# A change to a kernel

A Trainium2 kernel in Tile for eight cores. Each change is traced through the code before it is run; then its result is given, and at the end why.

## The inputs

From the reference program:

~~~python
D_MODEL = 1024
BATCH = 1
SEQ = 1024
DEPTH = 1
CTX_LEN = 256
GRID_W = 64
A_CHUNK = 2 * GRID_W
A_WIDTH = D_MODEL
A_GROUPS = 8
A_GROUP_DIM = A_WIDTH // A_GROUPS
GLA_HEADS = 4
GLA_DK = D_MODEL // 2
GLA_DV = D_MODEL
GLA_HEAD_K = GLA_DK // GLA_HEADS
GLA_HEAD_V = GLA_DV // GLA_HEADS
GLA_GATE_RANK = 16
GLA_TAU = 16.0
GLA_CHUNK = 64
N_EXPERTS = 16
N_EXPERT_GROUPS = 4
EXPERTS_PER_GROUP = N_EXPERTS // N_EXPERT_GROUPS
TOP_K = 2
D_EXPERT = 3 * D_MODEL // 2
MOE_BLOCK = 128
EPS = 1e-6
IN_SIZES = (2 * A_WIDTH, GLA_DK, GLA_DK, GLA_DV, GLA_DV, GLA_GATE_RANK, GLA_GATE_RANK, 2 * D_MODEL)
IN_COLS = sum(IN_SIZES)
kernel_name = "hybrid_gmlp_gla_moe_diffusion_block"
_drawn_inputs = setup_float32
def setup_float32(seed: int = 0) -> dict:
    key = jax.random.key(0)
    ks = iter(jax.random.split(key, 32))
    nrm = lambda shape, std: jax.random.normal(next(ks), shape, jnp.float32) * std
    L = DEPTH
    return {
        "x": nrm((BATCH, SEQ, D_MODEL), 1.0),
        "c": nrm((BATCH, D_MODEL), 1.0),
        "ctx": nrm((BATCH, CTX_LEN, D_MODEL), 1.0),
        "c_ctx": nrm((D_MODEL,), 1.0),
        "w_mod": nrm((L, D_MODEL, 6 * D_MODEL), 0.5 * D_MODEL ** -0.5),
        "b_mod": nrm((L, 6 * D_MODEL), 0.01),
        "g_norm1": 1.0 + nrm((L, D_MODEL), 0.01),
        "g_norm2": 1.0 + nrm((L, D_MODEL), 0.01),
        "w_in": nrm((L, D_MODEL, IN_COLS), D_MODEL ** -0.5),
        "w_gate2": nrm((L, 2, GLA_GATE_RANK, GLA_DK), GLA_GATE_RANK ** -0.5),
        "b_gate2": nrm((L, 2, GLA_DK), 0.1),
        "gla_norm_g": 1.0 + nrm((L, GLA_DV), 0.01),
        "sgu_ln_g": 1.0 + nrm((L, A_WIDTH), 0.01),
        "sgu_ln_b": nrm((L, A_WIDTH), 0.01),
        "sgu_w": nrm((L, A_GROUPS, A_CHUNK, A_CHUNK), A_CHUNK ** -0.5),
        "sgu_b": 1.0 + nrm((L, A_GROUPS, A_CHUNK), 0.01),
        "w_branch_a": nrm((L, A_WIDTH, D_MODEL), A_WIDTH ** -0.5),
        "w_branch_b": nrm((L, GLA_DV, D_MODEL), GLA_DV ** -0.5),
        "b_branch": nrm((L, 2 * D_MODEL), 0.01),
        "w_out": nrm((L, D_MODEL, D_MODEL), D_MODEL ** -0.5),
        "w_router": nrm((D_MODEL, N_EXPERTS), D_MODEL ** -0.5),
        "b_router": nrm((N_EXPERTS,), 0.01),
        "w_exp_gate": nrm((L, N_EXPERTS, D_MODEL, D_EXPERT), D_MODEL ** -0.5),
        "w_exp_up": nrm((L, N_EXPERTS, D_MODEL, D_EXPERT), D_MODEL ** -0.5),
        "w_exp_down": nrm((L, N_EXPERTS, D_EXPERT, D_MODEL), D_EXPERT ** -0.5),
        "g_final": 1.0 + nrm((D_MODEL,), 0.01),
    }
def setup_float32(seed=0):
    import zlib
    import numpy as np
    out = dict(_drawn_inputs(seed))
    spreads = {}
    factors = {'ctx': 3.81,
     'c_ctx': 5.384,
     'g_norm1': 5.775,
     'g_norm2': 18.203,
     'b_gate2': 4.632,
     'gla_norm_g': 99.708,
     'sgu_ln_g': 94.17,
     'sgu_ln_b': 92.332,
     'sgu_b': 64.0,
     'b_branch': 28.855,
     'b_router': 33.769,
     'g_final': 168.021}
    for name, (base, spread) in spreads.items():
        noise = np.random.default_rng([zlib.crc32(name.encode()), seed]).standard_normal(out[name].shape)
        drawn = base * np.exp(spread * noise) if base else spread * noise
        out[name] = __import__('jax').numpy.asarray(drawn.astype(out[name].dtype))
    for name, factor in factors.items():
        out[name] = (out[name] * factor).astype(out[name].dtype)
    return out
def setup_inputs():
    return {k: jnp.asarray(v).astype(jnp.bfloat16) for k, v in setup_float32(0).items()}
~~~

## The kernel

This version passes the check below. Parts that the changes do not touch are left out, as marked.

~~~python
import math
from concourse import mybir
import concourse.bass as bass
from concourse.kernels.custom_comms.mesh import (
    tile_mesh_allgather_device,
    tile_mesh_alltoall_device,
)
BF = mybir.dt.bfloat16
F32 = mybir.dt.float32
I32 = mybir.dt.int32
U32 = mybir.dt.uint32
ALU = mybir.AluOpType
ACTF = mybir.ActivationFunctionType
AXL = mybir.AxisListType
AX = ("core_a", "core_b", "hbm")
RG = [list(range(8))]
EPS = 1e-6
CAP = 192
OV = 64
K = 1024
def input_shard_spec():
    return {
        "x": (None, AX, None),
        "ctx": (None, AX, None),
        "gla_norm_g": (None, AX),
        "w_exp_gate": (None, AX, None, None),
        "w_exp_up": (None, AX, None, None),
        "w_exp_down": (None, AX, None, None),
    }
def kernel(tc, ins, outs):
    nc = tc.nc
    V, S, G, T, SY = nc.vector, nc.scalar, nc.gpsimd, nc.tensor, nc.sync
# ... lines 33 to 35 left out
    dp = tc.tile_pool(name="dram", bufs=1, space=bass.MemoryType.DRAM)
    with sp as sp, bp as bp, pp as pp, dp as dp:
        cnt = [0]
        def small(shape, dt=F32, name=None):
            cnt[0] += 1
            return sp.tile(shape, dt, name=name or f"sm{cnt[0]}")
        def big(shape, dt, off, name):
            return bp.tile(shape, dt, offset=int(off * K), name=name)
        def ps(shape, dt=F32):
            cnt[0] += 1
            return pp.tile(shape, dt, name=f"ps{cnt[0]}", tag="ps")
        def rsqrt(out, src, eps=EPS, steps=3):
            shp = [src.shape[0], src.shape[1]]
            v, t = small(shp), small(shp)
            V.tensor_scalar(v[:], src, eps, None, op0=ALU.add)
            yi = out.bitcast(I32)
            V.tensor_scalar(yi, v[:].bitcast(I32), 1, None, op0=ALU.logical_shift_right)
            V.tensor_scalar(yi, yi, -1.0, float(0x5F3759DF), op0=ALU.mult, op1=ALU.add)
            V.tensor_scalar(v[:], v[:], -0.5, None, op0=ALU.mult)
            for _ in range(steps):
                V.tensor_tensor(t[:], out, out, op=ALU.mult)
                V.tensor_tensor(t[:], t[:], v[:], op=ALU.mult)
                V.scalar_tensor_tensor(out, t[:], 1.5, out, op0=ALU.add, op1=ALU.mult)
        def ag(out, in_, stream=None):
            tile_mesh_allgather_device(tc, out, in_, "R p f -> S p R f", replica_groups=RG, stream=stream)
        def split(hi, lo, src):
            S.copy(hi, src)
            V.tensor_tensor(lo, src, hi, op=ALU.subtract)
        def acc(out, pairs, first=True, last=True):
            n = len(pairs)
            for i, (l, r) in enumerate(pairs):
                T.matmul(out, lhsT=l, rhs=r, start=(first and i == 0), stop=(last and i == n - 1))
        order_sp = tc.manual_schedule(engines={mybir.EngineType.SP})
        order_sp.__enter__()
        pid = SY.partition_id()
        hd = pid // 2
        cvec = small([128, 2, 8], BF)
        SY.dma_start(out=cvec[:, 0], in_=ins["c"][0].rearrange("(p k) -> p k", k=8))
        SY.dma_start(out=cvec[:, 1], in_=ins["c_ctx"].rearrange("(p k) -> p k", k=8))
        rows = small([64, 128], BF)
        SY.dma_start(out=rows[24:30], in_=ins["b_mod"][0].rearrange("(s q) -> s q", q=1024)[:, bass.ds(pid * 128, 128)])
        S.dma_start(out=rows[0:8], in_=ins["g_norm1"][0].rearrange("(r p) -> r p", p=128))
        wmod = big([128, 6, 8, 128], BF, 118, "wmod")
        wm = ins["w_mod"][0].rearrange("(p k) f -> p k f", k=8)
        xt = big([128, 1024], BF, 130, "xt")
        ct = big([32, 1024], BF, 132, "ct")
        for m in (1, 0):
            SY.dma_start(out=wmod[:, m], in_=wm[:, :, bass.ds(pid * 128 + 1024 * m, 128)])
        S.dma_start(out=xt[:], in_=ins["x"][0])
        S.dma_start(out=ct[:], in_=ins["ctx"][0])
        S.dma_start(out=rows[8:16], in_=ins["g_norm2"][0].rearrange("(r p) -> r p", p=128))
        S.dma_start(out=rows[16:24], in_=ins["g_final"].rearrange("(r p) -> r p", p=128))
        S.dma_start(out=rows[32:33], in_=ins["gla_norm_g"][0].rearrange("(r p) -> r p", p=128))
        SY.dma_start(out=rows[30:31], in_=ins["b_branch"][:, bass.ds(pid * 128, 128)])
        SY.dma_start(out=rows[31:32], in_=ins["b_branch"][:, bass.ds(pid * 128 + 1024, 128)])
        SY.dma_start(out=rows[33:35], in_=ins["b_gate2"][0, :, bass.ds(hd * 128, 128)])
        wi = ins["w_in"][0].rearrange("(k p) f -> p k f", p=128)
        wlr = small([128, 8, 32], BF, "wlr")
        SY.dma_start(out=wlr[:], in_=wi[:, :, 5120:5152])
        winK = big([128, 8, 128], BF, 166, "winK")
        winVV = big([128, 2, 8, 128], BF, 168, "winVV")
# ... lines 97 to 99 left out
        def wcols(dst, c0):
            SY.dma_start(out=dst, in_=wi[:, :, bass.ds(c0, 128)])
        wcols(winK[:], hd * 128 + 2560)
        wcols(winVV[:, 0], pid * 128 + 3072)
        def load_mod2():
            for m in range(2, 6):
                SY.dma_start(out=wmod[:, m], in_=wm[:, :, bass.ds(pid * 128 + 1024 * m, 128)])
        wg2 = small([64, 2, 128], BF)
        V.memset(wg2[:], 0.0)
        for d in range(2):
            for a in range(2):
                SY.dma_start(out=wg2[32 * a + 16 * d : 32 * a + 16 * d + 16, d], in_=ins["w_gate2"][0, d, :, bass.ds(hd * 128, 128)])
        ones = small([128, 128], BF, "ones")
        G.memset(ones[:], 1.0)
        ident = small([128, 128], BF, "ident")
        G.affine_select(out=ident[:], in_=ones[:], pattern=[[1, 128]], compare_op=ALU.is_equal, fill=0.0, base=0, channel_multiplier=-1)
# ... lines 116 to 120 left out
        G.affine_select(out=mask[:, 0], in_=ones[:], pattern=[[1, 128]], compare_op=ALU.is_ge, fill=0.0, base=0, channel_multiplier=-1)
        G.memset(mask[0:64, 0, 64:128], 0.0)
        G.affine_select(out=mask[:, 1], in_=ones[:], pattern=[[-1, 128]], compare_op=ALU.is_ge, fill=0.0, base=0, channel_multiplier=1)
        G.memset(mask[64:128, 1, 0:64], 0.0)
        tri = small([128, 128], BF, "tri")
        G.affine_select(out=tri[:], in_=ones[:], pattern=[[1, 128]], compare_op=ALU.is_ge, fill=0.0, base=-1, channel_multiplier=-1)
# ... lines 127 to 166 left out
        def modpart(m0, m1):
            n = m1 - m0
            pm = ps([128, n, 4])
            for m in range(m0, m1):
                for k in range(8):
                    T.matmul(pm[:, m - m0], lhsT=wmod[:, m, k], rhs=sc[:, k], start=(k == 0), stop=(k == 7))
            mine = small([128, n, 2], F32)
            V.tensor_tensor(mine[:], pm[:, :, 0:2], vec[:, 24 + m0 : 24 + m1].unsqueeze(2).broadcast_to([128, n, 2]), op=ALU.add)
            V.tensor_tensor(mine[:], mine[:], pm[:, :, 2:4], op=ALU.add)
            mv_ = small([128, 8, n, 2], F32)
            ag(mv_[:].rearrange("p r a b -> p r (a b)"), mine[:].rearrange("p a b -> p (a b)"))
            return mv_
        mod1 = modpart(0, 2)
        xT = small([128, 8, 128], BF, "xT")
# ... lines 181 to 183 left out
        own = ((xt, 128, 0), (ct, 32, 1))
        for (src, n, col) in own:
            S.activation(junk[:n], src[:], ACTF.Square, accum_out=ss[:n, col : col + 1])
        V.tensor_scalar(ss[:], ss[:], 1.0 / 1024, None, op0=ALU.mult)
        rr = small([128, 2])
        rsqrt(rr[:], ss[:])
        xr = []
        for (src, n, col) in own:
            dg = big([n, 128], F32, 138 + 0.5 * col, f"dg{col}")
            V.tensor_scalar(dg[:], ident_f[:n], rr[:n, col : col + 1], None, op0=ALU.mult)
            pt = ps([128, 8, n], BF)
            for k in range(8):
                T.transpose(pt[:, k], src[:, k * 128 : (k + 1) * 128], ident[:n, :n])
            xsb = xT if col == 0 else big([128, 8, n], BF, 139, "xTc")
            S.copy(xsb[:], pt[:])
            prb = ps([128, n])
            T.matmul(prb[:], lhsT=ones_f[:n], rhs=dg[:, :n], start=True, stop=True)
            xr_ = big([128, 8, n], F32, 142 + 4 * col, f"xr{col}")
            V.tensor_tensor(xr_[:], xsb[:], prb[:].unsqueeze(1).broadcast_to([128, 8, n]), op=ALU.mult)
            xr.append(xr_)
        A = small([128, 8, 2])
        V.scalar_tensor_tensor(
            A[:], mod1[:, :, 1], 1.0, vec[:, 0:8].unsqueeze(2).broadcast_to([128, 8, 2]), op0=ALU.add, op1=ALU.mult
        )
        hsx = big([128, 2, 8, 128], BF, 176, "hsx")
        hsc = big([128, 8, 2, 32], BF, 172, "hsc")
        h32 = big([128, 8, 128], F32, 147, "h32")
        c32 = big([128, 8, 32], F32, 151, "c32")
        hx_hi = big([128, 8, 8, 128], BF, 0, "hx_hi")
        hx_lo = big([128, 8, 8, 128], BF, 16, "hx_lo")
        hcx = big([128, 8, 8, 2, 32], BF, 32, "hcx")
        hT = [hx_hi, hx_lo]
        V.tensor_tensor(c32[:], xr[1][:], A[:, :, 1:2].broadcast_to([128, 8, 32]), op=ALU.mult)
        V.tensor_tensor(c32[:], c32[:], mod1[:, :, 0, 1:2].broadcast_to([128, 8, 32]), op=ALU.add)
        V.tensor_copy(hsc[:, :, 0], c32[:])
        V.tensor_tensor(hsc[:, :, 1], c32[:], hsc[:, :, 0], op=ALU.subtract)
        ag(hcx[:].rearrange("p r k a t -> p r (k a t)"), hsc[:].rearrange("p k a t -> p (k a t)"), stream="c")
        for k in range(8):
            if k < 6:
                S.activation(hsx[:, 0, k], xr[0][:, k], ACTF.Identity, scale=A[:, k, 0:1], bias=mod1[:, k, 0, 0:1])
            else:
                V.tensor_scalar(hsx[:, 0, k], xr[0][:, k], A[:, k, 0:1], mod1[:, k, 0, 0:1], op0=ALU.mult, op1=ALU.add)
        ag(hx_hi[:].rearrange("p r k t -> p r (k t)"), hsx[:, 0].rearrange("p k t -> p (k t)"), stream="b")
        for k in range(8):
            V.tensor_scalar(h32[:, k], xr[0][:, k], A[:, k, 0:1], mod1[:, k, 0, 0:1], op0=ALU.mult, op1=ALU.add)
        V.tensor_tensor(hsx[:, 1], h32[:], hsx[:, 0], op=ALU.subtract)
        KA = [(k, a) for k in range(8) for a in range(2)]
        plr = ps([32, 160])
        acc(plr[:, 0:128], [(wlr[:, k], hsx[:, a, k]) for k, a in KA])
        acc(plr[:, 128:160], [(wlr[:, k], hsc[:, k, a]) for k, a in KA])
        lro = small([64, 160], BF, "lro")
        V.tensor_copy(lro[0:32], plr[:])
        V.tensor_tensor(lro[32:64], plr[:], lro[0:32], op=ALU.subtract)
        lrA = big([64, 8, 160], BF, 158, "lrA")
        ag(lrA[:], lro[:], stream="d")
        ag(hx_lo[:].rearrange("p r k t -> p r (k t)"), hsx[:, 1].rearrange("p k t -> p (k t)"), stream="b")
        C_U, C_R, C_GB, C_GA = winU, winB2[:, 0], winB2[:, 1], winB2[:, 2]
        wcols(winQ[:], hd * 128 + 2048)
# ... lines 242 to 245 left out
        load_mod2()
        def wload(nm, off):
            w = big([128, 8, 1024], BF, off, nm)
            for j in range(4):
                SY.dma_start(
                    out=w[:, 2 * j : 2 * j + 2],
                    in_=ins[nm][0].rearrange("(k p) f -> p k f", p=128)[:, 2 * j : 2 * j + 2],
                )
            return w
        def eload(nm_, e, off):
            n = 12 if nm_ == "w_exp_down" else 8
            w = big([128, n, 12288 // n], BF, off, f"{nm_}{e}")
            src = ins[nm_][0, e].rearrange("(k p) f -> p k f", p=128)
            for j in range(0, n, 2):
                SY.dma_start(out=w[:, j : j + 2], in_=src[:, j : j + 2])
            return w
        sgw = big([128, 8, 128], BF, 102, "sgw")
        SY.dma_start(out=sgw[:], in_=ins["sgu_w"][0].rearrange("g t s -> t g s"))
        wab = [wload("w_branch_a", 142)]
        sgb = small([1, 8, 128], BF, "sgb")
        SY.dma_start(out=sgb[:], in_=ins["sgu_b"][0:1])
        lng = big([128, 1024], BF, 114, "lng")
        SY.dma_start(out=lng[:], in_=ins["sgu_ln_g"].broadcast_to([128, 1024]))
        lnb = big([128, 1024], BF, 116, "lnb")
        SY.dma_start(out=lnb[:], in_=ins["sgu_ln_b"].broadcast_to([128, 1024]))
        wr = small([128, 8, 16], BF, "wr")
        SY.dma_start(out=wr[:], in_=ins["w_router"].rearrange("(k p) e -> p k e", p=128))
        br = small([1, 16], BF, "br")
        SY.dma_start(out=br[:], in_=ins["b_router"].rearrange("(a e) -> a e", a=1))
        gate0 = eload("w_exp_gate", 0, 118)
        qT = big([128, 1024], F32, 60, "qT")
        kT = big([128, 1280], F32, 64, "kT")
        v = big([128, 10, 128], F32, 69, "v")
        sndA = big([128, 8, 256], F32, 40, "sndA")
        sndB = big([128, 8, 384], F32, 48, "sndB")
        hTc = big([128, 8, 2, 8, 32], BF, 182, "hTc")
        def half(a, h, k):
            return hT[a][:, 4 * h : 4 * h + 4, k]
        for a2 in range(2):
            V.tensor_copy(hTc[:, :, a2].rearrange("p k r t -> p r k t"), hcx[:, :, :, a2])
        pkc = ps([128, 256])
        acc(pkc[:], [(winK[:, k], hTc[:, k, a2].rearrange("p r t -> p (r t)")) for k, a2 in KA])
        S.copy(kT[:, 0:256], pkc[:])
        for j in range(2):
            p = ps([128, 128])
            acc(p[:], [(hTc[:, k, a, 4 * j : 4 * j + 4].rearrange("p r t -> p (r t)"), winVV[:, 0, k]) for k, a in KA])
            S.copy(v[:, j], p[:])
        pkq = [ps([128, 512]) for _ in range(4)]
        for a in range(2):
            for i, p in enumerate(pkq):
                pass
                acc(p[:], [((winK, winQ)[i // 2][:, k], half(a, i % 2, k)) for k in range(8)], first=(a == 0), last=(a == 1))
        for i, p in enumerate(pkq):
            if i < 2:
                S.copy(kT[:, 256 + 512 * i : 768 + 512 * i], p[:])
            else:
                V.tensor_copy(qT[:, 512 * (i - 2) : 512 * (i - 2) + 512], p[:])
        qb = small([128, 1], F32, "qb")
# ... lines 304 to 306 left out
        for d in range(2):
            bg = vec[:, 33 + d : 34 + d]
            for j, (t0, n) in enumerate(((0, 256), (256, 512), (768, 512))):
                p = ps([128, 512])
                rhs = lrA[:, :, 128:160] if j == 0 else lrA[:, 4 * j - 4 : 4 * j, 0:128]
                T.matmul(p[:, :n], lhsT=wg2[:, d], rhs=rhs, start=True, stop=True)
                S.activation(a0[:, d, t0 : t0 + n], p[:, :n], ACTF.Abs, bias=bg)
                V.tensor_scalar(zm[:, d, t0 : t0 + n], p[:, :n], bg, 0.0, op0=ALU.add, op1=ALU.min)
        S.activation(a0[:], a0[:], ACTF.Exp, scale=-1.0)
        for d in range(2):
            S.activation(a0[:, d], a0[:, d], ACTF.Ln, bias=1.0)
        b = big([128, 2, 1280], F32, 74, "b")
        for d in range(2):
            V.tensor_tensor(zm[:, d], zm[:, d], a0[:, d], op=ALU.subtract)
            if d == 0:
                V.tensor_tensor_scan(b[:, d], rmask[:], zm[:, d], 0.0, op0=ALU.mult, op1=ALU.add)
            else:
                V.tensor_tensor_scan(b[:, d, ::-1], rmask[:], zm[:, d, ::-1], 0.0, op0=ALU.mult, op1=ALU.add)
        dl = small([128, 2, 20], F32, "dl")
        qi = big([128, 2, 1024], F32, 94, "qi")
        ki = big([128, 2, 1280], F32, 102, "ki")
        ks = big([128, 2, 1280], F32, 84, "ks")
        for d in range(2):
            last = 63 if d == 0 else 0
            S.activation(dl[:, d], b[:, d].rearrange("p (n c) -> p n c", c=64)[:, :, last], ACTF.Exp, scale=1.0 / 16)
            S.activation(ki[:, d], b[:, d], ACTF.Exp, scale=-1.0 / 16)
            S.activation(qi[:, d], b[:, d, 256:], ACTF.Exp, scale=1.0 / 16, bias=qb[:])
            V.tensor_tensor(ki[:, d], kT[:], ki[:, d], op=ALU.mult)
            V.tensor_tensor(qi[:, d], qT[:], qi[:, d], op=ALU.mult)
            G.tensor_tensor(
                ks[:, d].rearrange("p (n c) -> p n c", c=64),
                ki[:, d].rearrange("p (n c) -> p n c", c=64),
                dl[:, d].unsqueeze(2).broadcast_to([128, 20, 64]),
                op=ALU.mult,
            )
        for r in range(8):
            p = ps([128, 256])
            acc(p[:], [(hT[a][:, r, k], winVV[:, :, k]) for k, a in KA])
            V.tensor_copy(v[:, 2 + r], p[:, 0:128])
            S.copy(sndA[:, r, 0:128], p[:, 128:256])
        S.activation(sndA[:, :, 0:128], sndA[:, :, 0:128], ACTF.Gelu_apprx_tanh)
        def cproj(c0, h):
            p = ps([128, 512])
            acc(p[:], [(c0[:, k], half(a, h, k)) for k, a in KA])
            return p
        hb = small([128, 3], F32, "hb")
        V.tensor_scalar(hb[:], vec[:, 30:33], 0.5, None, op0=ALU.mult)
        def gate(gi, c0, h):
            p = cproj(c0, h)
            S.activation(
                sndB[:, 4 * h : 4 * h + 4, 128 * gi : 128 + 128 * gi],
                p[:].rearrange("p (r t) -> p r t", t=128),
                ACTF.Tanh,
                scale=0.5,
                bias=hb[:, gi : gi + 1],
            )
        def rproj(h):
            p = cproj(C_R, h)
            tr = big([128, 512], F32, 32 + 2 * h, f"tr{h}")
            S.activation(tr[:], p[:], ACTF.Tanh, scale=0.5)
            V.scalar_tensor_tensor(tr[:], tr[:], 1.0, p[:], op0=ALU.add, op1=ALU.mult)
            V.tensor_scalar(
                sndB[:, 4 * h : 4 * h + 4, 256:384], tr[:].rearrange("p (r t) -> p r t", t=128), hb[:, 2:3], None, op0=ALU.mult
            )
        mod2 = modpart(2, 6)
        def md(seg, k):
            return mod2[:, k, seg - 2, 0:1]
        wrf = small([128, 8, 16], F32)
        V.tensor_copy(wrf[:], wr[:])
# ... lines 376 to 384 left out
        for h in range(2):
            p = cproj(C_U, h)
            S.activation(sndA[:, 4 * h : 4 * h + 4, 128:256], p[:].rearrange("p (r t) -> p r t", t=128), ACTF.Gelu_apprx_tanh)
        rcvA = big([128, 8, 256], F32, 158, "rcvA")
        tile_mesh_alltoall_device(tc, rcvA[:], sndA[:], replica_groups=RG, stream="b")
        pw = ps([128, 8, 128], BF)
        for g in range(8):
            T.transpose(pw[:, g], sgw[:, g], ident[:])
        sgT = big([128, 8, 128], BF, 112, "sgT")
        S.copy(sgT[:], pw[:])
        ksT = big([128, 2, 10, 128], F32, 74, "ksT")
        for d in range(2):
            for (j0, n) in ((0, 4), (4, 4), (8, 2)):
                p = ps([128, 4, 128])
                for i in range(n):
                    T.transpose(p[:, i], ks[:, d, 128 * (j0 + i) : 128 * (j0 + i) + 128], ident_f[:])
                S.copy(ksT[:, d, j0 : j0 + n], p[:, :n])
        att = big([128, 2, 8, 128], F32, 60, "att")
        for d in range(2):
            for j in range(2):
# ... lines 405 to 412 left out
        def state(d, i):
            return st[d][:, i - 1] if i < 4 else Sb[d][:, order[d][i] - 4]
        def steps(g):
            for d in range(2):
                kvp = [ps([128, 2, 128]) for _ in range(2)]
                todo = range(4 * g, min(4 * g + 4, 19))
                for i in todo:
                    c = order[d][i]
                    pr = slice(64 * (c % 2), 64 * (c % 2) + 64)
                    T.matmul(kvp[c % 2][:, i % 4 // 2], lhsT=ksT[pr, d, c // 2], rhs=v[pr, c // 2], start=True, stop=True)
                for i in todo:
                    c = order[d][i]
                    kv = kvp[c % 2][:, i % 4 // 2]
                    if i == 0:
                        V.tensor_copy(state(d, 1), kv)
                    else:
                        V.scalar_tensor_tensor(state(d, i + 1), state(d, i), dl[:, d, c : c + 1], kv, op0=ALU.mult, op1=ALU.add)
        steps(0)
# ... lines 431 to 437 left out
        steps(4)
        gate(0, C_GA, 0)
        vgt = rcvA[:, :, 0:128]
        bst = small([128, 2, 6])
# ... lines 442 to 456 left out
        for j in range(2):
            p = ps([128, 4, 128])
            for i in range(4):
                r = 4 * j + i
                T.matmul(p[:, i], lhsT=v[:, 2 + r], rhs=att[:, 0, r], start=True, stop=False)
                for d in range(2):
                    for hh in range(2):
                        c = 2 * r + hh
                        T.matmul(
                            p[:, i, 64 * hh : 64 * hh + 64],
                            lhsT=Sb[d][:, c],
                            rhs=qi[:, d, 64 * c : 64 * c + 64],
                            start=False,
                            stop=False,
                            skip_group_check=True,
                        )
                T.matmul(p[:, i], lhsT=v[:, 2 + r], rhs=att[:, 1, r], start=False, stop=True)
            S.copy(osnd[:, 4 * j : 4 * j + 4], p[:])
        orc = big([128, 8, 128], F32, 78, "orc")
        tile_mesh_alltoall_device(tc, orc[:], osnd[:], replica_groups=RG, stream="c")
        AT = big([128, 2, 8, 128], BF, 36, "AT")
        for j in range(2):
            jj = slice(4 * j, 4 * j + 4)
            p = ps([128, 4, 128])
            for i in range(4):
                g = 4 * j + i
                acc(p[:, i], [(vnh[:, 0, g], sgT[:, g]), (vnh[:, 1, g], sgT[:, g]), (ones[0:1, :], sgb[:, g])])
            u = rcvA[:, jj, 128:256]
            V.tensor_tensor(u, p[:], u, op=ALU.mult)
            split(AT[:, 0, jj], AT[:, 1, jj], u)
        gate(0, C_GA, 1)
        rcvB = big([128, 8, 384], F32, 0, "rcvB")
        tile_mesh_alltoall_device(tc, rcvB[:], sndB[:], replica_groups=RG, stream="b")
        GA_, GB_, SR_ = slice(0, 128), slice(128, 256), slice(256, 384)
        wab.append(wload("w_branch_b", 44))
        wab.append(wload("w_out", 20))
        down0 = eload("w_exp_down", 0, 166)
        osq = big([128, 8, 128], F32, 64, "osq")
        S.activation(osq[:], orc[:], ACTF.Square)
        po = ps([128, 4])
        for h in range(4):
            acc(po[:, h : h + 1], [(osq[:, 2 * h + j], o256[:]) for j in range(2)])
        ro = small([128, 4])
        rsqrt(ro[:], po[:])
        dgo = big([128, 4, 128], F32, 72, "dgo")
        for h in range(4):
            V.tensor_scalar(dgo[:, h], ident_f[:], ro[:, h : h + 1], None, op0=ALU.mult)
        def lin(w, src, j):
            p = ps([128, 4, 128])
            for i in range(4):
                d = 4 * j + i
                acc(p[:, i], [(w[:, k, 128 * d : 128 * d + 128], src[:, a, k]) for k, a in KA])
            return p
        gat = big([128, 8, 128], F32, 60, "gat")
        ya = [lin(wab[0], AT, 0)]
        prb = ps([128, 4, 128])
        T.matmul(prb[:], lhsT=ones_f[:], rhs=dgo[:], start=True, stop=True)
        ya.append(lin(wab[0], AT, 1))
        BT32 = big([128, 8, 128], F32, 68, "BT32")
        V.tensor_tensor(BT32[:], orc[:], rcvB[:, :, SR_], op=ALU.mult)
        for j in range(2):
            V.tensor_tensor(BT32[:, j::2], BT32[:, j::2], prb[:], op=ALU.mult)
        BT = big([128, 2, 8, 128], BF, 82, "BT")
        split(BT[:, 0], BT[:, 1], BT32[:])
        for j in range(2):
            jj = slice(4 * j, 4 * j + 4)
            V.scalar_tensor_tensor(gat[:, jj], rcvB[:, jj, GA_], 1.0, ya[j][:], op0=ALU.add, op1=ALU.mult)
        warm = small([128, 2])
        S.activation(warm[:, 0:1], gat[:, 7, 0:1], ACTF.Exp, scale=0.0)
        yb = [lin(wab[1], BT, j) for j in range(2)]
        up0 = eload("w_exp_up", 0, 142)
        down1 = eload("w_exp_down", 1, 48)
        GT32 = big([128, 8, 128], F32, 86, "GT32")
        GT = big([128, 2, 8, 128], BF, 90, "GT")
        for j in range(2):
            jj = slice(4 * j, 4 * j + 4)
            V.scalar_tensor_tensor(GT32[:, jj], rcvB[:, jj, GB_], 1.0, yb[j][:], op0=ALU.add, op1=ALU.mult)
            V.tensor_tensor(GT32[:, jj], gat[:, jj], GT32[:, jj], op=ALU.add)
            split(GT[:, 0, jj], GT[:, 1, jj], GT32[:, jj])
        g1h = small([128, 8])
        V.tensor_scalar(g1h[:], mod2[:, :, 0, 0], 0.5, None, op0=ALU.mult)
        A2 = small([128, 8])
        V.scalar_tensor_tensor(A2[:], mod2[:, :, 2, 0], 1.0, vec[:, 8:16], op0=ALU.add, op1=ALU.mult)
        yo = [lin(wab[2], GT, j) for j in range(2)]
        x1 = small([128, 8, 128], F32, "x1")
        sq = big([128, 8, 128], BF, 102, "sq")
        hA = big([128, 8, 128], F32, 94, "hA")
        hi = big([128, 8, 128], BF, 98, "hi")
        lo = big([128, 8, 128], BF, 100, "lo")
        for j in range(2):
            jj = slice(4 * j, 4 * j + 4)
            for k in range(4 * j, 4 * j + 4):
                V.scalar_tensor_tensor(x1[:, k], yo[j][:, k % 4], g1h[:, k : k + 1], xT[:, k], op0=ALU.mult, op1=ALU.add)
                V.tensor_scalar(hA[:, k], x1[:, k], A2[:, k : k + 1], None, op0=ALU.mult)
            split(hi[:, jj], lo[:, jj], hA[:, jj])
            S.activation(sq[:, jj], x1[:, jj], ACTF.Square)
        pr2, pl, ph = ps([128, 1]), ps([128, 16]), ps([128, 8, 128], BF)
        for j in range(2):
            kk = range(4 * j, 4 * j + 4)
            acc(pr2[:], [(sq[:, k], o1024[:]) for k in kk], first=(j == 0), last=(j == 1))
            acc(pl[:], [((hi, lo)[a][:, k], wr[:, k]) for a in range(2) for k in kk], first=(j == 0), last=(j == 1))
            for k in kk:
                T.transpose(ph[:, k], hi[:, k], ident[:])
        r2 = small([128, 1])
        rsqrt(r2[:], pr2[:], steps=2)
        ag_s = big([128, 1024], BF, 12, "ag_s")
        S.activation(ag_s[:], ph[:].rearrange("p a b -> p (a b)"), ACTF.Copy, scale=r2[:])
        h2d = dp.tile([1024, 1024], BF, name="h2d")
        tile_mesh_allgather_device(tc, h2d[:], ag_s[:], "R p f -> S (R p) f", replica_groups=RG, stream="b")
        lg = small([128, 16])
        V.scalar_tensor_tensor(lg[:], pl[:], r2[:], cb[:], op0=ALU.mult, op1=ALU.add)
        nm = small([128, 1])
        V.tensor_reduce(nm[:], lg[:], axis=AXL.X, op=ALU.max, negate=True)
        pr_ = small([128, 4, 4])
        S.activation(pr_[:].rearrange("p a b -> p (a b)"), lg[:], ACTF.Exp, bias=nm[:])
        pairs = small([128, 4, 6])
        V.tensor_tensor(pairs[:, :, 0:3], pr_[:, :, 0:3], pr_[:, :, 1:4], op=ALU.add)
        V.tensor_tensor(pairs[:, :, 3:5], pr_[:, :, 0:2], pr_[:, :, 2:4], op=ALU.add)
        V.tensor_tensor(pairs[:, :, 5:6], pr_[:, :, 0:1], pr_[:, :, 3:4], op=ALU.add)
# ... lines 576 to 591 left out
        pall = small([128, 8, 16], U32, "pall")
        ag(pall[:], pay[:], stream="c")
        eq = small([128, 2, 8, 2], F32, "eq")
        for i in range(2):
# ... lines 596 to 598 left out
        M = Mp[:, 7:15]
# ... lines 600 to 609 left out
        P_ = big([128, 8, 2, CAP], BF, 72, "P_")
        PT = big([128, 3, 1024], BF, 78, "PT")
        xg = big([128, 8, 2, CAP], BF, 84, "xg")
        xs = big([128, 3, 1024], BF, 0, "xs")
        hh = big([128, 2, 12, CAP], BF, 90, "hh")
# ... lines 615 to 617 left out
        def gather(p, xrow):
            pc_, ix = small([128, 2]), small([128, 1], I32)
            V.tensor_copy(pc_[:], p[:])
            V.scalar_tensor_tensor(ix[:], pc_[:, 1:2], 128.0, pc_[:, 0:1], op0=ALU.mult, op1=ALU.add)
            G.indirect_dma_start(
                out=xrow, out_offset=None, in_=h2d[:, :], in_offset=bass.IndirectOffsetOnAxis(ap=ix[:, 0:1], axis=0)
            )
        def slotsum(parts, rhs):
            p = ps([128, 2])
            for sl, lh, e in parts:
                for r in range(8):
                    T.matmul(p[sl], lhsT=lh(r), rhs=rhs(r, e), start=(r == 0), stop=(r == 7))
            return p
        def tok(r, e):
            return prc[:, r]
        def wt(r, e):
            return whl[:, r, e]
# ... lines 635 to 666 left out
        def transposed(dst, p):
            V.tensor_tensor(dst, p, sh2.unsqueeze(2).broadcast_to([128, 8, p.shape[2]]), op=ALU.add)
        def pt_block(dst, get):
            p = ps([128, 8, 128], BF)
            for r in range(8):
                for (sl, src) in get(r):
                    T.transpose(p[sl, r], src, ident[:])
            S.copy(dst, p[:].rearrange("p a b -> p (a b)"))
        for sb in range(2):
            pt_block(PT[:, sb], lambda r: [(slice(0, 128), P_[:, r, sb, 0:128])])
        pt_block(PT[:, 2], lambda r: [(slice(64 * e, 64 * e + 64), P_[:, r, e, 128:192]) for e in range(2)])
        for sb in (0, 2, 1):
            p = ps([128, 8, 128], BF)
            for d in range(8):
                T.transpose(p[:, d], xs[:, sb, 128 * d : 128 * d + 128], ident[:])
            if sb < 2:
                transposed(xg[:, :, sb, 0:128], p[:])
            else:
                for e in range(2):
                    transposed(xg[:, :, e, 128:192], p[:, :, 64 * e : 64 * e + 64])
        gate1 = eload("w_exp_gate", 1, 0)
        up1 = eload("w_exp_up", 1, 24)
        wexp = [(gate0, up0, down0), (gate1, up1, down1)]
        def gate_up(e, src, n, dst):
            for f in range(12):
                p = ps([128, 2, n])
                for i in range(2):
                    w = wexp[e][i]
                    for k in range(8):
                        T.matmul(p[:, i], lhsT=w[:, k, 128 * f : 128 * f + 128], rhs=src(k), start=(k == 0), stop=(k == 7))
                S.activation(dst(f), p[:, 0], ACTF.Silu)
                V.tensor_tensor(dst(f), dst(f), p[:, 1], op=ALU.mult)
        for e in range(2):
            gate_up(e, lambda k: xg[:, k, e], CAP, lambda f: hh[:, e, f])
        nx = nc.values_load(nxi[0:1, 0:1], min_val=0, max_val=13)
        V.tensor_scalar(rk[:], rk[:], -float(CAP - OV), None, op0=ALU.add)
        with tc.If(nx > 0):
            with tc.For_i(0, nx, 1):
# ... lines 705 to 707 left out
                xgo = big([128, 8, 2, OV], BF, 84, "xgo")
                hho = big([128, 2, 12, OV], BF, 86, "hho")
                V.tensor_scalar(rk[:], rk[:], -float(OV), None, op0=ALU.add)
                for r in range(8):
                    for e in range(2):
                        V.tensor_scalar(Po[:, r, e], iota[:, 0:OV], rk[:, r, e : e + 1], None, op0=ALU.is_equal)
                ob = [(slice(64 * e, 64 * e + 64), lambda r, e=e: Po[:, r, e], e) for e in range(2)]
                gather(slotsum(ob, tok), xso[:])
                V.tensor_reduce(swt[:, 3:4], slotsum(ob, wt)[:], axis=AXL.X, op=ALU.add)
                pt_block(PTo[:], lambda r: [(slice(64 * e, 64 * e + 64), Po[:, r, e]) for e in range(2)])
                p = ps([128, 8, 128], BF)
                for d in range(8):
                    T.transpose(p[:, d], xso[:, 128 * d : 128 * d + 128], ident[:])
                for e in range(2):
                    transposed(xgo[:, :, e], p[:, :, 64 * e : 64 * e + 64])
                for e in range(2):
                    gate_up(e, lambda k: xgo[:, k, e], OV, lambda f: hho[:, e, f])
                yo_ = big([128, 1024], BF, 76, "yo_")
                for j, (k0, n) in enumerate(pieces):
                    cs_ = slice(128 * k0, 128 * (k0 + n))
                    p = ps([128, 128 * n])
                    for e in range(2):
                        acc(p[64 * e : 64 * e + 64], [(hho[:, e, f], wexp[e][2][:, f, cs_]) for f in range(12)])
                    V.tensor_scalar(yo_[:, cs_], p[:], swt[:, 3:4], None, op0=ALU.mult)
                    for d in range(n):
                        for th_ in range(2):
                            p = ps([128, 512])
                            dd = k0 + d
                            T.matmul(p[:], lhsT=yo_[:, 128 * dd : 128 * dd + 128], rhs=PTo[:, 512 * th_ : 512 * th_ + 512], start=True, stop=True)
                            ysl = ys[j][:, 4 * th_ : 4 * th_ + 4, d]
                            V.scalar_tensor_tensor(ysl, p[:].rearrange("p (r t) -> p r t", t=128), md(5, dd), ysl, op0=ALU.mult, op1=ALU.add)
        gfb = big([128, 1024], BF, 142, "gfb")
        SY.dma_start(out=gfb[:], in_=ins["g_final"].rearrange("(a d) -> a d", a=1).broadcast_to([128, 1024]))
        yx = big([128, 3, 1024], BF, 84, "yx")
        yr = [big([128, 8, n, 128], BF, 118 + 2 * k0, f"yr{k0}") for k0, n in pieces]
        def down(j):
            k0, n = pieces[j]
            cs_ = slice(128 * k0, 128 * (k0 + n))
            for e in range(2):
                p = ps([128, 128 * n])
                acc(p[:], [(hh[:, e, f, 0:128], wexp[e][2][:, f, cs_]) for f in range(12)])
                V.tensor_scalar(yx[:, e, cs_], p[:], swt[:, e : e + 1], None, op0=ALU.mult)
            p = ps([128, 128 * n])
            for e in range(2):
                acc(p[64 * e : 64 * e + 64], [(hh[:, e, f, 128:192], wexp[e][2][:, f, cs_]) for f in range(12)])
            V.tensor_scalar(yx[:, 2, cs_], p[:], swt[:, 2:3], None, op0=ALU.mult)
        def combine(j):
            k0, n = pieces[j]
            for d in range(n):
                for th_ in range(2):
                    p = ps([128, 512])
                    dd = k0 + d
                    acc(p[:], [(yx[:, sb, 128 * dd : 128 * dd + 128], PT[:, sb, 512 * th_ : 512 * th_ + 512]) for sb in range(3)])
                    ysl = ys[j][:, 4 * th_ : 4 * th_ + 4, d]
                    V.scalar_tensor_tensor(ysl, p[:].rearrange("p (r t) -> p r t", t=128), md(5, dd), ysl, op0=ALU.mult, op1=ALU.add)
            tile_mesh_alltoall_device(
                tc, yr[j][:].rearrange("p r k t -> p r (k t)"), ys[j][:].rearrange("p r k t -> p r (k t)"), replica_groups=RG, stream="bcd"[j]
            )
        def gather_x1(j):
            k0, n = pieces[j]
            p = ps([128, 128 * n])
            for i in range(n):
                T.matmul(p[:, 128 * i : 128 * i + 128], lhsT=x1[:, k0 + i], rhs=ident_f[:], start=(i == 0), stop=False, skip_group_check=True)
            return p
        def gather_sum(j, p):
            k0, n = pieces[j]
            for i in range(n):
                for r in range(8):
                    T.matmul(p[:, 128 * i : 128 * i + 128], lhsT=yr[j][:, r, i], rhs=ident[:], start=False, stop=False, skip_group_check=True)
            T.matmul(p[:], lhsT=ones[0:1, :], rhs=zrow[:, 0 : 128 * n], start=False, stop=True, skip_group_check=True)
            S.activation(junk2[:, 0 : 128 * n], p[:], ACTF.Square, accum_out=ssf[:, j : j + 1])
        zrow = big([1, 512], BF, 138, "zrow")
        G.memset(zrow[:], 0.0)
        junk2 = big([128, 512], F32, 134, "junk2")
        ssf = small([128, 3])
        down(0)
        combine(0)
        down(1)
        combine(1)
        down(2)
        x2 = [gather_x1(j) for j in range(3)]
        combine(2)
        S.activation(warm[:, 1:2], hh[:, 1, 11, 0:1], ACTF.Sqrt, scale=0.0, bias=1.0)
        for j in range(3):
            gather_sum(j, x2[j])
# ... lines 793 to 810 left out
~~~

## The check

Each version is built for the chip and then run in the instruction-level simulator with its race detector on. The run must end, and the outputs must be finite and agree with the reference within bounds. A version can fail by a data race, a semaphore race, a deadlock, NaN or inf, wrong values, a read of memory that it has not written, or a refusal by the build. The simulator fills memory that was never written with NaN and refuses most reads of bytes that still belong to an earlier tile. Tile gives a tile its slot at its first write; tiles of one tag take their slots in the order in which the code first writes them, while other ready work may be reordered; a deadlock over slots is found when the kernel is built. The race detector takes semaphore waits and drains, with what follows from them, as order. Queue order serves between TensorE's matmuls and transposes, except in the row-tile case below; on another engine it does not order a compute instruction's write after an earlier compute instruction's read, whatever the distance. It also counts as data races, when nothing orders them, two engines on one PSUM bank and 32-partition quadrant, reads included; two matmuls from different row tiles of one tiling mode into one bank and quadrant; and two Pool instructions in which different Q7 cores both read or both write the same 16 partitions, the cores being counted from each operand's start partition. A wait on an engine's compute instruction covers its earlier compute instructions. Most reads of SBUF or PSUM bytes last written under another tensor's name are refused, padding included.

## Change 1, to the kernel above

~~~diff
--- before.py
+++ after.py
@@ -69,6 +69,9 @@
         order_sp.__enter__()
         pid = SY.partition_id()
         hd = pid // 2
+        warm = small([128, 3])
+        V.memset(warm[:], 0.0)
+        S.activation(warm[:, 2:3], warm[:, 2:3], ACTF.Exp)
         cvec = small([128, 2, 8], BF)
         SY.dma_start(out=cvec[:, 0], in_=ins["c"][0].rearrange("(p k) -> p k", k=8))
         SY.dma_start(out=cvec[:, 1], in_=ins["c_ctx"].rearrange("(p k) -> p k", k=8))
@@ -219,10 +222,7 @@
         V.tensor_tensor(hsc[:, :, 1], c32[:], hsc[:, :, 0], op=ALU.subtract)
         ag(hcx[:].rearrange("p r k a t -> p r (k a t)"), hsc[:].rearrange("p k a t -> p (k a t)"), stream="c")
         for k in range(8):
-            if k < 6:
-                S.activation(hsx[:, 0, k], xr[0][:, k], ACTF.Identity, scale=A[:, k, 0:1], bias=mod1[:, k, 0, 0:1])
-            else:
-                V.tensor_scalar(hsx[:, 0, k], xr[0][:, k], A[:, k, 0:1], mod1[:, k, 0, 0:1], op0=ALU.mult, op1=ALU.add)
+            S.activation(hsx[:, 0, k], xr[0][:, k], ACTF.Identity, scale=A[:, k, 0:1], bias=mod1[:, k, 0, 0:1])
         ag(hx_hi[:].rearrange("p r k t -> p r (k t)"), hsx[:, 0].rearrange("p k t -> p (k t)"), stream="b")
         for k in range(8):
             V.tensor_scalar(h32[:, k], xr[0][:, k], A[:, k, 0:1], mod1[:, k, 0, 0:1], op0=ALU.mult, op1=ALU.add)
@@ -273,6 +273,14 @@
         br = small([1, 16], BF, "br")
         SY.dma_start(out=br[:], in_=ins["b_router"].rearrange("(a e) -> a e", a=1))
         gate0 = eload("w_exp_gate", 0, 118)
+        dn = {}
+        def load_dn(e, i, off, n=4):
+            w = big([128, n, 1024], BF, off, f"down{e}{i}")
+            src = ins["w_exp_down"][0, e].rearrange("(k p) f -> p k f", p=128)
+            for j in range(0, n, 2):
+                SY.dma_start(out=w[:, j : j + 2], in_=src[:, 4 * i + j : 4 * i + j + 2])
+            for j in range(n):
+                dn[e, 4 * i + j] = w[:, j]
         qT = big([128, 1024], F32, 60, "qT")
         kT = big([128, 1280], F32, 64, "kT")
         v = big([128, 10, 128], F32, 69, "v")
@@ -333,7 +341,7 @@
             S.activation(qi[:, d], b[:, d, 256:], ACTF.Exp, scale=1.0 / 16, bias=qb[:])
             V.tensor_tensor(ki[:, d], kT[:], ki[:, d], op=ALU.mult)
             V.tensor_tensor(qi[:, d], qT[:], qi[:, d], op=ALU.mult)
-            G.tensor_tensor(
+            V.tensor_tensor(
                 ks[:, d].rearrange("p (n c) -> p n c", c=64),
                 ki[:, d].rearrange("p (n c) -> p n c", c=64),
                 dl[:, d].unsqueeze(2).broadcast_to([128, 20, 64]),
@@ -392,6 +400,8 @@
             T.transpose(pw[:, g], sgw[:, g], ident[:])
         sgT = big([128, 8, 128], BF, 112, "sgT")
         S.copy(sgT[:], pw[:])
+        load_dn(0, 0, 166)
+        load_dn(0, 2, 182)
         ksT = big([128, 2, 10, 128], F32, 74, "ksT")
         for d in range(2):
             for (j0, n) in ((0, 4), (4, 4), (8, 2)):
@@ -474,6 +484,12 @@
             S.copy(osnd[:, 4 * j : 4 * j + 4], p[:])
         orc = big([128, 8, 128], F32, 78, "orc")
         tile_mesh_alltoall_device(tc, orc[:], osnd[:], replica_groups=RG, stream="c")
+        gate(0, C_GA, 1)
+        rcvB = big([128, 8, 384], F32, 0, "rcvB")
+        tile_mesh_alltoall_device(tc, rcvB[:], sndB[:], replica_groups=RG, stream="b")
+        GA_, GB_, SR_ = slice(0, 128), slice(128, 256), slice(256, 384)
+        wab.append(wload("w_branch_b", 44))
+        wab.append(wload("w_out", 20))
         AT = big([128, 2, 8, 128], BF, 36, "AT")
         for j in range(2):
             jj = slice(4 * j, 4 * j + 4)
@@ -484,13 +500,6 @@
             u = rcvA[:, jj, 128:256]
             V.tensor_tensor(u, p[:], u, op=ALU.mult)
             split(AT[:, 0, jj], AT[:, 1, jj], u)
-        gate(0, C_GA, 1)
-        rcvB = big([128, 8, 384], F32, 0, "rcvB")
-        tile_mesh_alltoall_device(tc, rcvB[:], sndB[:], replica_groups=RG, stream="b")
-        GA_, GB_, SR_ = slice(0, 128), slice(128, 256), slice(256, 384)
-        wab.append(wload("w_branch_b", 44))
-        wab.append(wload("w_out", 20))
-        down0 = eload("w_exp_down", 0, 166)
         osq = big([128, 8, 128], F32, 64, "osq")
         S.activation(osq[:], orc[:], ACTF.Square)
         po = ps([128, 4])
@@ -521,11 +530,11 @@
         for j in range(2):
             jj = slice(4 * j, 4 * j + 4)
             V.scalar_tensor_tensor(gat[:, jj], rcvB[:, jj, GA_], 1.0, ya[j][:], op0=ALU.add, op1=ALU.mult)
-        warm = small([128, 2])
         S.activation(warm[:, 0:1], gat[:, 7, 0:1], ACTF.Exp, scale=0.0)
         yb = [lin(wab[1], BT, j) for j in range(2)]
         up0 = eload("w_exp_up", 0, 142)
-        down1 = eload("w_exp_down", 1, 48)
+        load_dn(0, 1, 174)
+        load_dn(1, 0, 48)
         GT32 = big([128, 8, 128], F32, 86, "GT32")
         GT = big([128, 2, 8, 128], BF, 90, "GT")
         for j in range(2):
@@ -537,7 +546,17 @@
         V.tensor_scalar(g1h[:], mod2[:, :, 0, 0], 0.5, None, op0=ALU.mult)
         A2 = small([128, 8])
         V.scalar_tensor_tensor(A2[:], mod2[:, :, 2, 0], 1.0, vec[:, 8:16], op0=ALU.add, op1=ALU.mult)
-        yo = [lin(wab[2], GT, j) for j in range(2)]
+        first = [ps([128, 128]) for _ in range(4)]
+        for kh in range(2):
+            for d in range(4):
+                acc(
+                    first[d][:],
+                    [(wab[2][:, k, 128 * d : 128 * d + 128], GT[:, a, k]) for a in range(2) for k in range(4 * kh, 4 * kh + 4)],
+                    first=(kh == 0),
+                    last=(kh == 1),
+                )
+        second = lin(wab[2], GT, 1)
+        yo = [p[:] for p in first] + [second[:, i] for i in range(4)]
         x1 = small([128, 8, 128], F32, "x1")
         sq = big([128, 8, 128], BF, 102, "sq")
         hA = big([128, 8, 128], F32, 94, "hA")
@@ -546,10 +565,11 @@
         for j in range(2):
             jj = slice(4 * j, 4 * j + 4)
             for k in range(4 * j, 4 * j + 4):
-                V.scalar_tensor_tensor(x1[:, k], yo[j][:, k % 4], g1h[:, k : k + 1], xT[:, k], op0=ALU.mult, op1=ALU.add)
+                V.scalar_tensor_tensor(x1[:, k], yo[k], g1h[:, k : k + 1], xT[:, k], op0=ALU.mult, op1=ALU.add)
+            S.activation(sq[:, jj], x1[:, jj], ACTF.Square)
+            for k in range(4 * j, 4 * j + 4):
                 V.tensor_scalar(hA[:, k], x1[:, k], A2[:, k : k + 1], None, op0=ALU.mult)
             split(hi[:, jj], lo[:, jj], hA[:, jj])
-            S.activation(sq[:, jj], x1[:, jj], ACTF.Square)
         pr2, pl, ph = ps([128, 1]), ps([128, 16]), ps([128, 8, 128], BF)
         for j in range(2):
             kk = range(4 * j, 4 * j + 4)
@@ -559,10 +579,11 @@
                 T.transpose(ph[:, k], hi[:, k], ident[:])
         r2 = small([128, 1])
         rsqrt(r2[:], pr2[:], steps=2)
-        ag_s = big([128, 1024], BF, 12, "ag_s")
+        ag_s = big([128, 1024], BF, 56, "ag_s")
         S.activation(ag_s[:], ph[:].rearrange("p a b -> p (a b)"), ACTF.Copy, scale=r2[:])
         h2d = dp.tile([1024, 1024], BF, name="h2d")
         tile_mesh_allgather_device(tc, h2d[:], ag_s[:], "R p f -> S (R p) f", replica_groups=RG, stream="b")
+        load_dn(1, 1, 56, 8)
         lg = small([128, 16])
         V.scalar_tensor_tensor(lg[:], pl[:], r2[:], cb[:], op0=ALU.mult, op1=ALU.add)
         nm = small([128, 1])
@@ -686,7 +707,7 @@
                     transposed(xg[:, :, e, 128:192], p[:, :, 64 * e : 64 * e + 64])
         gate1 = eload("w_exp_gate", 1, 0)
         up1 = eload("w_exp_up", 1, 24)
-        wexp = [(gate0, up0, down0), (gate1, up1, down1)]
+        wexp = [(gate0, up0), (gate1, up1)]
         def gate_up(e, src, n, dst):
             for f in range(12):
                 p = ps([128, 2, n])
@@ -727,7 +748,7 @@
                     cs_ = slice(128 * k0, 128 * (k0 + n))
                     p = ps([128, 128 * n])
                     for e in range(2):
-                        acc(p[64 * e : 64 * e + 64], [(hho[:, e, f], wexp[e][2][:, f, cs_]) for f in range(12)])
+                        acc(p[64 * e : 64 * e + 64], [(hho[:, e, f], dn[e, f][:, cs_]) for f in range(12)])
                     V.tensor_scalar(yo_[:, cs_], p[:], swt[:, 3:4], None, op0=ALU.mult)
                     for d in range(n):
                         for th_ in range(2):
@@ -745,11 +766,11 @@
             cs_ = slice(128 * k0, 128 * (k0 + n))
             for e in range(2):
                 p = ps([128, 128 * n])
-                acc(p[:], [(hh[:, e, f, 0:128], wexp[e][2][:, f, cs_]) for f in range(12)])
+                acc(p[:], [(hh[:, e, f, 0:128], dn[e, f][:, cs_]) for f in range(12)])
                 V.tensor_scalar(yx[:, e, cs_], p[:], swt[:, e : e + 1], None, op0=ALU.mult)
             p = ps([128, 128 * n])
             for e in range(2):
-                acc(p[64 * e : 64 * e + 64], [(hh[:, e, f, 128:192], wexp[e][2][:, f, cs_]) for f in range(12)])
+                acc(p[64 * e : 64 * e + 64], [(hh[:, e, f, 128:192], dn[e, f][:, cs_]) for f in range(12)])
             V.tensor_scalar(yx[:, 2, cs_], p[:], swt[:, 2:3], None, op0=ALU.mult)
         def combine(j):
             k0, n = pieces[j]
~~~

### Trace

1. Hunks in order.
 - `warm` becomes [128, 3] at the top, with a memset and an in-place Exp on column 2.
 - hsx k = 6, 7 move from V to S.
 - `dn` and `load_dn` are new.
 - The ks multiply moves from G to V.
 - `load_dn(0, 0, 166)` and `load_dn(0, 2, 182)` come after sgT.
 - `gate(0, C_GA, 1)`, the sndB exchange, w_branch_b and w_out move ahead of AT, and down0 goes.
 - The old `warm` allocation goes; down1 becomes `load_dn(0, 1, 174)` and `load_dn(1, 0, 48)`.
 - yo becomes four PSUM tiles plus one.
 - sq moves ahead of hA.
 - ag_s moves from 12 to 56, followed by `load_dn(1, 1, 56, 8)`.
 - `wexp[e][2]` becomes `dn[e, f]`.

2. warm. `V.memset(warm[:], 0.0)` writes all three columns before `S.activation(warm[:, 2:3], warm[:, 2:3], ACTF.Exp)` reads one. The crossing from V to S is a dependency that Tile tracks, and Exp(0) = 1 is finite. The later writes go to columns 0 and 1 of the same tile, and their inputs `gat[:, 7, 0:1]` and `hh[:, 1, 11, 0:1]` are unchanged. Growth is 4 bytes.

3. hsx. S now covers k = 0..7 with `scale=A[:, k, 0:1]` and `bias=mod1[:, k, 0, 0:1]`, both [128, 1] SBUF operands, which the Trainium skill's ScalarE page allows. The lo part is `h32 - hsx[:, 0]`, so a rounding difference between the engines is absorbed there.

4. ks on V. Inputs are ki and dl, fp32 in SBUF, both from partition 0, so the two-quadrant hazard does not arise. The write-then-read of ki on the same engine needs a wait, which Tile makes. The output has 20 × 64 = 1280 elements, which matches.

5. load_dn indices. With n = 4 and i = 0, j = 0 reads src 0:2, j = 2 reads 2:4, keys (0, 0..3). With i = 2, src 8:12, keys (0, 8..11). With i = 1, keys (0, 4..7). `load_dn(1, 0, 48)` gives (1, 0..3). `load_dn(1, 1, 56, 8)` has j = 0, 2, 4, 6, src 4:6 up to 10:12, keys (1, 4..11). Are all 24 keys present once? Yes. Names down00, down02, down01, down10, down11 are distinct. Each `dn` entry is [128, 1024], so `[:, cs_]` has the old shape.

6. Early loads. down00 is 4 × 1024 × 2 = 8 KiB, bytes 166 to 174. Printed occupants: winK 166–168, winVV 168–172, hsc 172–173. Last printed readers are the r loop (winVV), the pkq loop (winK) and the plr matmuls and exchange (hsc), all earlier in code. down02 covers 182–190, exactly hTc, last read by the v loop for j = 0, 1. rcvA ends at 158 + 8 = 166. Could SP stall in a cycle here? It waits only for work written earlier, and none of that needs a later SP instruction.
 Offsets of winU, winQ, winB2, Sb, st, vnh and osnd are in omitted lines. If winB2 lay in 166–174 or 182–190, `gate(0, C_GA, 0)` would still read it. Nothing printed shows that, and the late load at 174 leaves 174–182 alone until both C_GA gates are past.

7. Moved exchange. `gate(0, C_GA, 1)` reads hT, writes `sndB[:, 4:8, 0:128]`, and the alltoall follows, so sndB is complete as before. rcvB, 8 × 384 × 4 = 12 KiB at 0–12, replaces hx_hi, whose last printed reader is this gate. w_out at 20–36 replaces hx_lo and the hcx and tr tiles, consumed by then. w_branch_b at 44–60 waits for sndA and sndB to be sent. Does AT, now later, need any of these? AT is 4 KiB at 36–40 and reads vnh, sgT, sgb and rcvA; of these sgT (112) and rcvA (158) lie elsewhere, and vnh is not printed. The streams keep their order, b after the earlier b and c before it. GA_, GB_, SR_ are still defined before use.

8. down01 and down10. 174–182 follows hsx at 176–180, sent and read long before. It comes after up0 on SP, and up0 at 142–158 waits for wab[0], whose `lin(wab[0], AT, 1)` precedes it. down10 at 48–56 waits for `yb`, the last reader of w_branch_b. The yb matmuls need BT and wab[1], both already issued, so SP's wait ends.

9. yo. For d = 0, kh = 0 runs a = 0, 1 and k = 0..3, eight matmuls, start on the first only; kh = 1 runs k = 4..7, stop on the last. Does interleaving four open groups clear another's bits? The PSUM page says a start clears the whole bank over the written quadrants; but each `ps` tile is padded to its own bank, so the four groups stay apart. All 16 (k, a) products are summed. `second` gives d = 4..7 through lin. `yo` has eight entries [128, 128], matching `yo[k]`. Slots: the four `first` tiles can be live at once, as pkq's four are. Reads of first[0..3] do not depend on `second`, and pr2, pl, ph come after all of them, so no waiting cycle forms. Each V op has one PSUM input.

10. sq. It reads x1[:, jj] after the four x1 writes of that j; hA then reads x1 as well, two reads. hi and lo still follow hA.

11. ag_s. 1024 × 2 = 2 KiB at 56–58. Its earlier owner is w_branch_b (44–60), released with yb; down10 ends at 56 and gat starts at 60. Then down11 takes 56–72, 8 × 1024 × 2 = 16 KiB, over ag_s, gat 60–64, osq 64–68 and BT32 68–72. gat's last reader is the GT32 add, and BT32's the split, both past. ag_s is read by the h2d allgather issued just before; the load must wait for that send. Could SP stall a peer? h2d is fresh and each core's send is issued ahead of its own load_dn, so the wait rests only on earlier work. P_ starts at 72, and the old down1 already occupied 48–72 from an earlier point.

12. Reads of dn. `down(j)` and the overflow loop use `dn[e, f]` for f = 0..11 and both e; every piece is loaded and none is overwritten by printed tiles: gfb 142, yr 118–134, yx 84–90, gate1 0–16, up1 24–40.

13. Weighing. No printed line gives a fault. The riskiest new access is down11 over ag_s at 56, closed by the allgather of `ag_s[:]` standing before `load_dn(1, 1, 56, 8)`, which makes Tile hold the load until the send is done. The remaining doubt is the unprinted offsets against the early loads at 166 and 182; a clash there would most likely show as a slot deadlock. The forecast is a pass.

Verdict before the run: it passes the check (chance of passing: 77 in 100).

### Result

The version passed the check.

## Why change 1 passed

A near version deadlocked:

~~~text
concourse.bass_interp.DeadlockException: Deadlock detected!
Tile zrow_3277 (needed by I-3278, InstMemset from kernel.py::800) is waiting for a slot of tag 'offset=141312 bytes=1024 bufs=1 align_bytes=32' of pool 'big' (bufs=1); live tiles on the bytes of that tag's free slots: w_exp_gate0_408.
Tile ag_s_1828 (needed by I-1829, InstActivation from kernel.py::583) is waiting for a slot of tag 'offset=57344 bytes=2048 bufs=1 align_bytes=32' of pool 'big' (bufs=1); live tiles on the bytes of that tag's free slots: w_exp_down1_1599.
[cut]
~~~

From that version to this one (the hunks that bear on the fault; 3 others are left out):

~~~diff
--- before.py
+++ after.py
@@ -274,10 +274,12 @@
         SY.dma_start(out=br[:], in_=ins["b_router"].rearrange("(a e) -> a e", a=1))
         gate0 = eload("w_exp_gate", 0, 118)
-        d0 = [None] * 3
-        def load_d0(i):
-            d0[i] = big([128, 4, 1024], BF, 166 + 8 * i, f"down0{i}")
-            src = ins["w_exp_down"][0, 0].rearrange("(k p) f -> p k f", p=128)
-            for j in (0, 2):
-                SY.dma_start(out=d0[i][:, j : j + 2], in_=src[:, 4 * i + j : 4 * i + j + 2])
+        dn = {}
+        def load_dn(e, i, off, n=4):
+            w = big([128, n, 1024], BF, off, f"down{e}{i}")
+            src = ins["w_exp_down"][0, e].rearrange("(k p) f -> p k f", p=128)
+            for j in range(0, n, 2):
+                SY.dma_start(out=w[:, j : j + 2], in_=src[:, 4 * i + j : 4 * i + j + 2])
+            for j in range(n):
+                dn[e, 4 * i + j] = w[:, j]
         qT = big([128, 1024], F32, 60, "qT")
         kT = big([128, 1280], F32, 64, "kT")
@@ -532,8 +534,6 @@
         yb = [lin(wab[1], BT, j) for j in range(2)]
         up0 = eload("w_exp_up", 0, 142)
-        load_d0(1)
-        down1 = eload("w_exp_down", 1, 48)
-        def wd(e, f):
-            return d0[f // 4][:, f % 4] if e == 0 else down1[:, f]
+        load_dn(0, 1, 174)
+        load_dn(1, 0, 48)
         GT32 = big([128, 8, 128], F32, 86, "GT32")
         GT = big([128, 2, 8, 128], BF, 90, "GT")
@@ -584,4 +584,5 @@
         h2d = dp.tile([1024, 1024], BF, name="h2d")
         tile_mesh_allgather_device(tc, h2d[:], ag_s[:], "R p f -> S (R p) f", replica_groups=RG, stream="b")
+        load_dn(1, 1, 56, 8)
         lg = small([128, 16])
         V.scalar_tensor_tensor(lg[:], pl[:], r2[:], cb[:], op0=ALU.mult, op1=ALU.add)
~~~

The place that could most easily break is the 48–72 KiB range, where expert 1's down weights meet `ag_s`.

In the near version `down1 = eload("w_exp_down", 1, 48)` fills all of 48–72 KiB before `ag_s` is first written. The message names that pair: `ag_s_1828` wants offset 57344, which is 56 KiB, and `w_exp_down1_1599` is live there. `down1` is freed only after its matmuls, whose other operand `hh` or `hho` comes from rows gathered out of `h2d`, which the exchange fills from `ag_s`. Each waits for the other. `zrow` is downstream: its 138 KiB (141312) lies in gate0's 118–142, and gate0 too is freed only after matmuls that need the gathered rows.

Here `load_dn(1, 0, 48)` takes only 48–56. `ag_s` then takes 56–58, and `load_dn(1, 1, 56, 8)` stands after the allgather that reads `ag_s`, so that load waits for that send and for earlier readers of the same bytes (`w_branch_b`, `gat`, `osq`, `BT32`), all already issued. The rule, from the code and the message: a tile must not need bytes whose live owner is freed only by work that depends on that tile. The kernel before the change kept the whole `down1` at 48–72, but its `ag_s` sat at 12–14.

On a chip. No chip run of this version is shown, and a pass in the simulator leaves that open.

The trace in hindsight. Step 11 decided it: `ag_s` written and sent first, the rest of the down weights loaded over it afterwards. Three spans, in two steps, are false. Step 8: "up0 at 142–158"; 8 × 1536 × 2 bytes is 24 KiB, so 142–166, reaching also over `rcvA`'s bytes. Step 12: "gate1 0–16, up1 24–40"; they are 0–24 and 24–48, up1 ending exactly where down10 begins. None of them changes the finding. Steps 6 and 7 rested partly on unprinted offsets (`winB2`, `vnh`), step 9 on the unprinted PSUM buffer count, step 12 on the unprinted `ys` and `pieces`. The pass settles that no slot deadlock arises there when the kernel is built, and that no clash there stops the run in the simulator.

To carry over. When a large weight load is placed over a buffer on the path to that weight's own matmuls, check that the buffer's first write stands before the load and that its last read does not wait for the load or for a later instruction of the load's queue; if not, split the load so the overlapping part comes after, or place the buffer elsewhere.
